# A change to a kernel

A Trainium2 kernel in raw Bass. Each change is traced through the code before it is run; then its result is given, and at the end why.

## The inputs

From the reference program:

~~~python
D_MODEL = 1024
BATCH = 1
SEQ = 256
DEPTH = 2
DEC_BATCH = 8
DEC_SEQ = 8
PAST_LEN = 2048
PAGE_SIZE = 128
D_MIX = D_MODEL
D_ATTN = D_MIX // 2
D_HG = D_MIX // 4
D_CONV = D_MIX - D_ATTN - D_HG
HEAD_DIM = 64
N_HEADS = D_ATTN // HEAD_DIM
N_KV_HEADS = 2
D_KV = N_KV_HEADS * HEAD_DIM
WINDOW = 128
ROPE_THETA = 10000.0
HG_DV = 64
HG_HEADS = D_HG // HG_DV
HG_DK = 64
D_FORGET = HG_HEADS * HG_DK
HG_CHUNK = 64
CONV_WIDTH = 3
D_IN = D_ATTN + 2 * D_KV + 2 * D_FORGET + 2 * D_HG + 3 * D_CONV
D_FF = 2816
FFN_RES_WEIGHT = 0.5
N_SUB = 3
RMS_EPS = 1e-6
NEG_BIG = -1e30
kernel_name = 'hymba_hgrn2_swa_conv_macaron_step'
F32 = jnp.float32
_drawn_inputs = setup_inputs
def setup_inputs(seed: int = 0) -> dict:
    key = jax.random.key(seed)
    ks = jax.random.split(key, 24)
    def nrm(k, shape, s):
        return jax.random.normal(k, shape, F32) * s
    win_buf = min(WINDOW, PAST_LEN)
    return {
        'x_prompt': nrm(ks[0], (BATCH, SEQ, D_MODEL), 1.0),
        'x_sample': nrm(ks[1], (DEC_BATCH, DEC_SEQ, D_MODEL), 1.0),
        'cache_k_win': nrm(ks[2], (DEPTH, DEC_BATCH, win_buf, N_KV_HEADS, HEAD_DIM), 1.0),
        'cache_v_win': nrm(ks[3], (DEPTH, DEC_BATCH, win_buf, N_KV_HEADS, HEAD_DIM), 1.0),
        'state_hgrn': nrm(ks[4], (DEPTH, DEC_BATCH, HG_HEADS, HG_DK, HG_DV), 0.5),
        'state_conv': nrm(ks[5], (DEPTH, DEC_BATCH, CONV_WIDTH - 1, D_CONV), 1.0),
        'c_prompt': nrm(ks[6], (BATCH, D_MODEL), 1.0),
        'c_sample': nrm(ks[7], (DEC_BATCH, D_MODEL), 1.0),
        'ada_w': nrm(ks[8], (DEPTH, D_MODEL, N_SUB * 3 * D_MODEL), 0.5 * D_MODEL ** -0.5),
        'ada_b': nrm(ks[9], (DEPTH, N_SUB * 3 * D_MODEL), 0.01),
        'norm_pre': 1.0 + nrm(ks[10], (DEPTH, N_SUB, D_MODEL), 0.05),
        'norm_post': 1.0 + nrm(ks[11], (DEPTH, N_SUB, D_MODEL), 0.05),
        'ffn_w_in': nrm(ks[12], (DEPTH, 2, D_MODEL, 2 * D_FF), D_MODEL ** -0.5),
        'ffn_w_out': nrm(ks[13], (DEPTH, 2, D_FF, D_MODEL), D_FF ** -0.5),
        'mix_w_in': nrm(ks[14], (DEPTH, D_MODEL, D_IN), D_MODEL ** -0.5),
        'mix_w_out': nrm(ks[15], (DEPTH, D_MIX, D_MODEL), D_MIX ** -0.5),
        'attn_sinks': nrm(ks[16], (DEPTH, N_HEADS), 0.5),
        'hgrn_lower_bounds': nrm(ks[17], (DEPTH, D_FORGET), 0.5),
        'hgrn_gnorm': 1.0 + nrm(ks[18], (DEPTH, HG_DV), 0.05),
        'conv_w': nrm(ks[19], (DEPTH, CONV_WIDTH, D_CONV), CONV_WIDTH ** -0.5),
    }
def setup_inputs(seed=0):
    import zlib
    import numpy as np
    out = dict(_drawn_inputs(seed))
    spreads = {}
    factors = {}
    for name, (base, spread) in spreads.items():
        noise = np.random.default_rng([zlib.crc32(name.encode()), seed]).standard_normal(out[name].shape)
        drawn = base * np.exp(spread * noise) if base else spread * noise
        out[name] = __import__('jax').numpy.asarray(drawn.astype(out[name].dtype))
    for name, factor in factors.items():
        out[name] = (out[name] * factor).astype(out[name].dtype)
    return out
~~~

## The kernel

This version passes the check below. Parts that the changes do not touch are left out, as marked.

~~~python
from contextlib import ExitStack
import numpy as np
import concourse.bass as bass
from concourse import mybir
F32 = mybir.dt.float32
F32R = mybir.dt.float32r
ACT = mybir.ActivationFunctionType
ALU = mybir.AluOpType
AX = mybir.AxisListType
P = 128
D = 1024
KT = D // P
DEPTH = 2
TP, NB, TS = 256, 8, 8
T = TP + NB * TS
NS = 1 + NB
DFF = 2816
FT = DFF // P
NH, NKV, HD, WIN = 8, 2, 64, 128
NG = NH // NKV
# ... lines 21 to 26 left out
IT_IN, IT_OUT, IT_MI, IT_MO = 11, 4, 5, 2
W_IN, W_OUT = KT * 256, (FT // 2) * 256
OFF_F0I = 0
OFF_F0O = OFF_F0I + IT_IN
OFF_MI = OFF_F0O + IT_OUT
OFF_MO = OFF_MI + IT_MI
OFF_F1I = OFF_MO + IT_MO
OFF_F1O = OFF_F1I + IT_IN
ITS = OFF_F1O + IT_OUT
# ... lines 36 to 42 left out
AT_GAP, AT_OUT, AT_FFN = {0: 16, 2: 40, 3: 56}, 24, {2: 32, 3: 48}
# ... lines 44 to 51 left out
Z_F, Z_Q, Z_I, Z_K, Z_V, Z_A, Z_CC, Z_CH, Z_G, Z_B = 0, 2, 4, 6, 7, 8, 12, 14, 16, 18
# ... lines 53 to 55 left out
NL = len(LEVELS)
NLS = 4
CH = 64
USED = [l * ITS + o for l in range(DEPTH) for o in (OFF_F0O + IT_OUT - 1, OFF_MO + IT_MO - 1, OFF_F1O + IT_OUT - 1)]
C_ID, C_ROT, C_ONE, C_BD, C_SEL = 0, 128, 256, 384, 512
# ... lines 61 to 67 left out
NC_ = C_RS + T
R_AB, R_PRE, R_POST, R_SINK, R_SINKS, R_GN, R_CW = 0, 72, 96, 120, 128, 130, 131
NR = 137
ACT_CHAIN = 7
POOL_CHAIN = 10
# ... lines 73 to 114 left out
def trunk(nc, A, O):
    ctx = ExitStack()
    with ctx:
        def sb(name, shape, dt=F32):
            return ctx.enter_context(nc.sbuf_tensor(name, shape, dt))
        def sem(name):
            return ctx.enter_context(nc.semaphore(name))
# ... lines 122 to 128 left out
        split = sb("split", [P, 4, W_OUT])
        ada = sb("ada", [P, 2, 1024])
        cst = sb("cst", [P, NC_])
# ... lines 132 to 145 left out
        dec = sb("dec", [P, 2, 12])
        mx = sb("mx1", [P, 20])
        den = sb("den", [P, 20])
        with ExitStack() as ffn_scope:
            hmh = ffn_scope.enter_context(nc.sbuf_tensor("hmh", [P, KT, T], F32R))
            hml = ffn_scope.enter_context(nc.sbuf_tensor("hml", [P, KT, T], F32R))
# ... lines 152 to 158 left out
        s0 = sb("s0", [P, 2, NB, 64])
        big = sb("big", [P, 4920])
        PS = ctx.enter_context(nc.psum_tensor("PS", [P, 8, 512], F32))
# ... lines 162 to 166 left out
        kk, bb, eb = yf[:, 0:640], yf[:, 640:1280], yf[:, 1280:1920]
# ... lines 168 to 174 left out
        ktok = kt_.rearrange("p (a b) -> p a b", a=3)
        LV = big[:, 0:3840].rearrange("p (l a t) -> p l (a t)", l=6, a=2)
        DS = tail[:, :, 0:512].rearrange("p s (c a v) -> p s c a v", c=2, a=2)
        vm = big[0:64, 1032:3080].rearrange("p (h b v) -> p h b v", h=4, b=NB)
        SC0 = big[:, 0:8 * 129].rearrange("p (h k) -> p h k", h=8)
        wt = [split[:, 2 * n:2 * n + 2, W_IN:W_OUT] for n in (0, 1)]
        SC1 = [w[:, :, 0:514].rearrange("p s (t k) -> p s t k", t=2) for w in wt]
        SS = [w[:, :, 514:707] for w in wt]
        va = big[:, 3860:4244].rearrange("p (a b) -> p a b", a=3)
        up = big[:, 4244:4920].rearrange("p (a t) -> p a t", a=2)
        PT = yf[:, 0:2048].rearrange("p (s t) -> p s t", s=4)
        qs = tail[:, 1, 512:768].rearrange("p (b r) -> p b r", b=NB)
        PT0 = sf[:, 0:1024].rearrange("p (s t) -> p s t", s=2)
        PC = yf[:, 2048:2560]
        PN = sf[0:64, 1536:2048]
        ident = cst[:, C_ID:C_ID + P]
        rotm = cst[:, C_ROT:C_ROT + P]
        ones = cst[:, C_ONE:C_ONE + P]
        bd = cst[:, C_BD:C_BD + P]
# ... lines 194 to 251 left out
        s_out = sem("s_out")
        s_st = sem("s_st")
        s_rt0 = sem("s_rt0")
        s_ach = sem("s_ach")
        s_dch = sem("s_dch")
        s_pch = sem("s_pch")
        s_held = sem("s_held")
        s_pch2 = sem("s_pch2")
# ... lines 260 to 266 stand in the diff
        MIN_ = A["m_in"].rearrange("l u p n -> (l u) p n")
        MOUT = A["m_out"].rearrange("l u p n -> (l u) p n")
        ADA = A["ada_w"]
        class Chain:
            def __init__(self, eng, s, per_layer):
                self.eng, self.s, self.per, self.base, self.n = eng, s, per_layer, 0, 0
            def mark(self, ins):
                self.n += 1
# ... lines 275 to 278 left out
            def link(self, ins):
                self.wait(self.mark(ins))
        def by_seq(t, k0, n):
            return t[:, k0:k0 + n, 1:NS].unsqueeze(3).to_broadcast([P, n, NB, TS])
        def seq(t):
            return t[:, :, TP:T].rearrange("p k (b t) -> p k b t", t=TS)
        def hold(eng):
            eng.sem_inc(s_held, 1)
        block = ctx.enter_context(nc.Block())
        @block.sync
        def _(sp):
            sp.dma_start(cT[:, :, 0:NS], A["c"]).then_inc(s_load, 16)
            sp.dma_start(cst[:, 0:C_COS], A["cst"][:, 0:C_COS]).then_inc(s_load, 16)
# ... lines 292 to 294 left out
            def piece(p):
                if HOMES[p] in taken:
                    sp.wait_ge(s_part, taken[HOMES[p]] + 2)
                taken[HOMES[p]] = p
                for half in (0, 1):
                    sp.dma_start(home(p)[half], ADA[p, :, 1024 * half:1024 * (half + 1)]).then_inc(s_ada[p % LANDS], 16)
            def weights(g, slot, src, width):
                sp.wait_ge(s_hi[slot], g + 1)
                sp.wait_ge(s_lo[slot], g + 1)
                sp.dma_start(raw[:, slot, 0:width], src).then_inc(s_raw[slot], 16)
# ... lines 305 to 309 left out
            def ffn_in(l, f, off):
                def both(it):
                    for slot in (0, 1):
                        weights(l * ITS + off + it, slot, WIN_[(l * 2 + f) * 2 * IT_IN + it * 2 + slot], W_IN)
                n = 3 * l + 2 * f
                if n == 0:
                    both(1)
                    sp.wait_ge(s_p0, 7)
                    piece(0)
                    sp.wait_ge(s_p0, 8)
                    for p in (1, 3, 5, 2):
                        piece(p)
                    for it in range(2, IT_IN):
                        both(it)
# ... lines 324 to 330 stand in the diff
                            piece(p)
                    if n == 3:
                        free_ffn((l - 1) * ITS + OFF_F1O + IT_OUT - 1, AT_GAP[2])
                    ahead = 8 if n in AT_FFN else 0
                    for it in range(1, ahead + 1):
                        piece(AT_FFN[n] + it - 1)
                        both(it)
                    hold(sp)
                    with sp.Fori(ahead + 1, IT_IN) as it:
                        both(it)
# ... lines 341 to 347 left out
            def ffn_out(l, f, off, p0):
                for it in range(IT_OUT):
                    for slot in (0, 1):
                        weights(l * ITS + off + it, slot, WOUT[(l * 2 + f) * 2 * IT_OUT + it * 2 + slot], W_OUT)
                    if it == 1 and p0 is not None:
                        sp.wait_ge(s_used[1], l * ITS + off + 1)
                        for p in range(p0, p0 + 3):
                            piece(p)
            for l in range(DEPTH):
                ffn_in(l, 0, OFF_F0I)
                ffn_out(l, 0, OFF_F0O, AT_GAP[3 * l])
                for it in range(IT_MI):
                    for slot in (0, 1):
                        weights(l * ITS + OFF_MI + it, slot, MIN_[l * 2 * IT_MI + it * 2 + slot], W_IN)
                    if it == 0:
                        free_ffn(l * ITS + OFF_F0O + IT_OUT - 1, AT_GAP[3 * l])
                        sp.wait_ge(s_part, AT_GAP[3 * l] + 9)
                        sp.dma_start(kc[:, :, 0:WIN], A["k"][l]).then_inc(s_cache, 16)
                        sp.dma_start(vc[:], A["v"][l]).then_inc(s_cache, 16)
                        sp.dma_start(s0[:], A["s"][l]).then_inc(s_cache, 16)
                def out_weights(it):
                    for slot in (0, 1):
                        weights(l * ITS + OFF_MO + it, slot, MOUT[l * 2 * IT_MO + it * 2 + slot], W_IN)
# ... lines 371 to 380 stand in the diff
                sp.wait_ge(ev["dss"], l + 1)
                for e in (0, 1):
                    sp.dma_start(O["sp"][l, e],
                                  DS[64 * e:64 * e + 64, 1, 1, :, 64 * e:64 * e + 64]).then_inc(s_st, 16)
                sp.wait_ge(ev["s0n"], l + 1)
                sp.dma_start(O["ss"][l], s0[:]).then_inc(s_out, 16)
                sp.wait_ge(ev["qk"], l + 1)
                sp.dma_start(O["kp"][l], z[:, Z_K, P:TP]).then_inc(s_out, 16)
                sp.dma_start(O["ks"][l], kc[:, :, TS:WIN + TS]).then_inc(s_out, 16)
                sp.dma_start(O["vp"][l], va[:, 1, :]).then_inc(s_out, 16)
                sp.dma_start(O["vs"][l, 0:WIN - TS], vc[TS:WIN, :, :]).then_inc(s_out, 16)
                sp.dma_start(O["vn"][l], va[0:64, 2, :]).then_inc(s_out, 16)
# ... lines 393 to 401 left out
        def _(pe):
            mm = nc.tensor.matmul
# ... lines 404 to 447 left out
            def y_stats(n, bank):
# ... lines 449 to 451 left out
                mm(PS[:, bank, 0:T], ones, sq[:, 1, :], start=False, stop=True).then_inc(s_pst, 1)
            def ffn_in(l, f, off):
                n = 3 * l + 2 * f
                def body(it, done=None, pieces=(), norm=None):
                    g = l * ITS + off + it
                    split_ready(0, g)
                    pe.wait_ge(s_gread, (2 * l + f) * IT_IN + it + 1)
# ... lines 459 to 464 left out
                    pe.wait_ge(s_uread, (2 * l + f) * IT_IN + it + 1)
# ... lines 466 to 483 left out
            def ffn_out(l, f, off):
                pe.wait_ge(s_hl, (2 * l + f) * IT_IN + (FT // 2 + 1) // 2 + 1)
                hold(pe)
                for it in range(IT_OUT):
                    g = l * ITS + off + it
                    bank = 2 * (it % 2)
                    if it == 0:
                        pe.wait_ge(s_gread, (2 * l + f + 1) * IT_IN + 1)
                    if it == 1:
                        pe.wait_ge(s_uread, (2 * l + f + 1) * IT_IN + 1)
# ... lines 494 to 533 left out
            def mixer(l):
# ... lines 535 to 537 left out
                def grams(n):
                    a, cp = groups[n]
                    bank = 2 - 2 * (n % 2)
# ... lines 541 to 543 left out
                    for i, lv in enumerate(LEVELS[:NL if cp < 2 else NLS]):
                        for c in members(cp):
                            for e in (0, 1):
                                rows = slice(64 * e, 64 * e + 64)
                                col = a * T + c * CH
# ... lines 549 to 558 left out
                def levels(n):
# ... lines 560 to 562 left out
                    top = NL if cp < 2 else NLS
                    for i in range(top):
                        for c in members(cp):
                            bank, col = place(a, c)
                            rows = slice(64 * (c % 2), 64 * (c % 2) + 64)
# ... lines 568 to 573 left out
                def unit(u):
                    if u:
                        pe.wait_ge(ev["un"], 6 * l + u)
                    hold(pe)
                    if u < 2:
                        rows = slice(64 * u, 64 * u + 64)
                        for b in range(NB):
                            q = qs[rows, b, :]
                            p0, c0 = 32 * (b % 4), 192 * (b // 4)
                            mm(PS[p0:p0 + 32, 6, c0:c0 + WIN], q, kc[rows, b, 0:WIN], start=True, stop=True)
                            last = mm(PS[p0:p0 + 32, 6, c0 + WIN:c0 + 192], q, kc[rows, :, WIN:WIN + TS],
                                      start=True, stop=True)
                    else:
                        n, s = (u - 2) // 2, (u - 2) % 2
                        rows = slice(64 * n, 64 * n + 64)
                        for t in (0, 1):
                            last = mm(PS[:, 6, t * 256:(t + 1) * 256], z[rows, Z_A + 2 * s + t, P:TP],
                                      z[rows, Z_K, 0:TP], start=True, stop=True)
                    last.then_inc(ev["us"], 1)
                pe.wait_ge(ev["kh"], l + 1)
                pe.wait_ge(ev["sn"], 3 * l + 3)
# ... lines 595 to 602 left out
                pe.wait_ge(ev["rp"], 3 * l + 3)
# ... lines 604 to 607 left out
                for n in range(6):
# ... lines 609 to 611 left out
                    if n == 4:
                        for c2 in (0, 1):
                            for b in (0, 1):
                                for c in (0, 1):
                                    rows = slice(64 * c, 64 * c + 64)
                                    last = mm(PS[:, 2 + c, c2 * 256 + b * P:c2 * 256 + (b + 1) * P],
                                              ktok[rows, c2, b * P:(b + 1) * P], vtok[rows, c2, b * P:(b + 1) * P],
                                              start=True, stop=True)
                        last.then_inc(ev["ds"], 1)
                    if n < 5:
                        unit(n + 1)
                for t in range(NG):
                    for n in (0, 1):
                        rows = slice(64 * n, 64 * n + 64)
# ... lines 626 to 631 stand in the diff
                for c in (1, 2, 3):
                    d = c - 1
                    for a in (0, 1):
                        bank, at = place(a, c)
                        last = mm(PS[:, bank, at:at + CH], DS[:, d // 2, d % 2, a, :],
# ... lines 637 to 719 stand in the diff
            def started(slot, k):
                if k == 0:
                    split_ready(slot, 0)
                pe.wait_ge(s_hml, k + 1)
                for t in (0, 1):
                    last = mm3(PS[:, 2 * slot + t, 0:T], slot, k * 256 + t * P, hmh[:, k, :], hml[:, k, :],
                               k == 0, k == KT - 1)
                if k == KT - 1:
# ... lines 728 to 754 left out
            for l in range(DEPTH):
# ... lines 756 to 759 left out
                for it in range(IT_MI):
# ... lines 761 to 773 left out
                    if it == 4:
                        pe.wait_ge(ev["sn"], 3 * l + 2)
# ... lines 776 to 782 left out
                    if it == 3:
                        pe.wait_ge(ev["sn"], 3 * l + 1)
                        rotated((Z_A + 1, Z_A + 2))
                mixer(l)
                for it in range(IT_MO):
                    g = l * ITS + OFF_MO + it
                    split_ready(0, g)
                    if it == 0:
                        pe.wait_ge(ev["mixl"], 4 * (l + 1))
# ... lines 792 to 807 left out
        def _(act):
            a_ = nc.scalar.activation
            ch = Chain(act, s_ach, ACT_CHAIN)
            def hi_split(slot, g, width):
                act.wait_ge(s_raw[slot], 16 * (g + 1))
                act.wait_ge(s_used[slot], g + 1)
                a_(WHI[:, slot, 0:width], raw[:, slot, 0:width], ACT.Copy).then_inc(s_hi[slot], 1)
            def ada_copy(c):
                act.wait_ge(s_part, PIECES * (c + 1) + 1)
                act.wait_ge(s_adt, c + 1)
                a_(adp[:], PS[:, 6 + c % 2, :], ACT.Copy).then_inc(s_adp, 1)
# ... lines 819 to 833 left out
            def feed(done, m, a, b):
# ... lines 835 to 839 left out
                a_(hmh[:, a:b, TP:T], sq[:, a:b, TP:T], ACT.Copy).then_inc(s_hmh, 1)
# ... lines 841 to 850 left out
            def squares(k, bank, pair_, m):
                n = pair_ // 4
                act.wait_ge(s_acc, pair_ + 1)
                if pair_ % 4 == 0:
                    act.wait_ge(ev["gs"], n + 2)
                if pair_ % 4 < 3:
                    a_(sq[:, 0:2, :], PS[:, bank:bank + 2, 0:T], ACT.Square).then_inc(s_sqd, 1)
                    gated(k, bank, m)
                else:
                    act.wait_ge(s_half, n + 1)
                    a_(sq[:, 0, :], PS[:, bank, 0:T], ACT.Square).then_inc(s_sqd, 1)
                    gated(k, bank, m)
                    act.wait_ge(s_used[1], USED[n] + 2)
                    a_(sq[:, 1, :], PS[:, bank + 1, 0:T], ACT.Square).then_inc(s_last, 1)
                gated(k + 1, bank + 1, m)
                return a_(y[:, k:k + 2, TP:T], PS[:, bank:bank + 2, TP:T], ACT.Copy)
            def ffn_in(l, f, off, turns):
                silu_set()
                def body(it, width):
# ... lines 870 to 879 left out
                    a_(hh[:, it * 2:it * 2 + 2, :], hf, ACT.Copy).then_inc(s_hh, 1)
# ... lines 881 to 894 left out
            def forget(l, it):
# ... lines 896 to 899 left out
                if it == 2:
                    act.wait_ge(ev["itp"], l + 1)
                    a_(vtok[:, 0:2, :], PS[:, 4, 0:512], ACT.Copy)
                    a_(vtok[0:64, 2, :], PS[0:64, 5, 0:256], ACT.Copy).then_inc(ev["it"], 1)
                    act.wait_ge(ev["d0"], 2 * l + 1)
                    a_(LV[:, 0:3, :], LV[:, 0:3, :], ACT.Exp).then_inc(ev["e0"], 1)
                    a_(eb, bb, ACT.Exp).then_inc(ev["eb"], 1)
# ... lines 907 to 911 left out
                if it == 4:
                    act.wait_ge(ev["vtp"], l + 1)
                    a_(va[:, 0:2, :], PS[:, 5, 0:256], ACT.Copy)
                    a_(va[0:64, 2, :], PS[0:64, 5, 256:384], ACT.Copy).then_inc(ev["vt"], 1)
            def mixer(l):
                def exps(tiles, at):
                    for i, t in enumerate(tiles):
                        last = a_(t, t, ACT.Exp, bias=mx[:, at + i:at + i + 1], accum_out=den[:, at + i:at + i + 1])
                    return last
                act.wait_ge(ev["ktp"], l + 1)
                a_(ktok[:, 0:2, :], PS[:, 4, 0:512], ACT.Copy)
# ... lines 923 to 964 stand in the diff
            silu_set()
            a_(cT[:, :, 0:NS], cT[:, :, 0:NS], ACT.Silu).then_inc(s_c, 1)
            act.wait_ge(ev["lbd"], 1)
            exp_set()
            a_(lbt[:, 0:DEPTH, :], lbt[:, 0:DEPTH, :], ACT.Exp).then_inc(ev["lbe"], 1)
            act.wait_ge(s_xin, 16)
            for k in range(KT):
                a_(sq[:, k, :], x[:, k, :], ACT.Square).then_inc(s_sqx, 1)
            hi_split(0, 0, W_IN)
# ... lines 974 to 977 left out
            def first_copy(k):
# ... lines 979 to 981 left out
                a_(adps[k % 2], PS[:, 6 + k % 2, 0:256], ACT.Copy).then_inc(s_a0, 1)
# ... lines 983 to 1044 left out
        def _(dve):
            v = nc.vector
            tt, ts, stt = v.tensor_tensor, v.tensor_scalar, v.scalar_tensor_tensor
            ch = Chain(dve, s_dch, 0)
            def lo_split(slot, g, width):
                dve.wait_ge(s_hi[slot], g + 2)
                tt(WLO[:, slot, 0:width], raw[:, slot, 0:width], WHI[:, slot, 0:width].bitcast(F32),
                   ALU.subtract).then_inc(s_lo[slot], 1)
            def mod_out(pair_):
                dve.wait_ge(s_adt, pair_ + 2)
                src = PS[:, 6 + pair_ % 2, :].rearrange("p (i g s) -> p g i s", i=4, g=4)
                for h in (0, 1):
# ... lines 1057 to 1060 left out
                    tt(out, src[:, 2 * h:2 * h + 2, :, 0:NS], b, ALU.add).then_inc(s_mod, 1)
# ... lines 1062 to 1071 left out
            def normed(a, b):
                tt(sq[:, a:b, :], x[:, a:b, :], rst[:].unsqueeze(1).to_broadcast([P, b - a, T]),
                   ALU.mult).then_inc(s_mt, 1)
            def samples(a, b):
                return sq[:, a:b, TP:T].rearrange("p k (b t) -> p k b t", t=TS)
            def shifted(done, m, a, b):
                dve.wait_ge(s_mt, done + 1)
                ch.link(tt(samples(a, b), samples(a, b), by_seq(mod[m], 16 + a, b - a), ALU.mult))
                tt(samples(a, b), samples(a, b), by_seq(mod[m], 8 + a, b - a), ALU.add).then_inc(s_ms, 1)
# ... lines 1081 to 1159 left out
            def ffn_out(l, f, off, m, sub, n):
# ... lines 1161 to 1165 left out
                if f == 0 or l < DEPTH - 1:
                    scale_ready(m, par).then_inc(ev["gs"], 1)
                else:
                    dve.sem_inc(ev["gs"], 1)
                dve.wait_ge(ev["gs"], n + 2)
# ... lines 1171 to 1182 left out
            def forget(l, it):
# ... lines 1184 to 1203 left out
                if it in (1, 2):
# ... lines 1205 to 1212 left out
                    stt(w, w, -1.0, w, ALU.mult, ALU.min).then_inc(ev["d0"], 1)
# ... lines 1214 to 1223 left out
                if it == 3:
                    dve.wait_ge(ev["eb"], l + 1)
                    e3 = eb.rearrange("p (a t) -> p a t", a=2)
                    v.tensor_copy(dec[:, :, 0:4], e3[:, :, CH - 1:TP:CH])
                    v.tensor_copy(dec[:, :, 4:12], e3[:, :, TP + TS - 1:T:TS]).then_inc(ev["dec"], 1)
            def sines(l, r):
                w = 2 if r < 2 else 1
                dve.wait_ge(ev["rot"], 3 * l + r + 1)
                if r == 2:
                    dve.wait_ge(ev["rp"], 3 * l + 1)
                tt(tail[:, r % 2, 0:w * T].rearrange("p (n t) -> p n t", n=w), PS[:, 4:4 + w, 0:T],
                   sinT.unsqueeze(1).to_broadcast([P, w, T]), ALU.mult).then_inc(ev["sn"], 1)
            def mixer(l):
                def masked(n):
                    rows, w = (slice(0, P), NL) if n % 3 < 2 else (slice(0, 64), NLS)
# ... lines 1239 to 1241 left out
                    for e in (0, 1):
                        tt(am[n % 2][rows, e, 0:w * CH], PS[rows, 2 - 2 * (n % 2) + e, 0:w * CH], gram[rows, 0:w * CH],
                           ALU.mult).then_inc(ev["am"], 1)
                def unit(u):
                    dve.wait_ge(ev["us"], 6 * l + u + 1)
                    if u < 2:
                        stt(SS[u][:, :, 0:192], PS[:, 6, 0:384].rearrange("p (g k) -> p g k", g=2), SCALE,
                            msks, ALU.mult, ALU.add).then_inc(ev["un"], 1)
                    else:
                        n, s = (u - 2) // 2, (u - 2) % 2
                        stt(SC1[n][:, s, :, 0:256], PS[:, 6, :].rearrange("p (t k) -> p t k", t=2), SCALE,
                            mskp.unsqueeze(1).to_broadcast([P, 2, 256]), ALU.mult, ALU.add).then_inc(ev["un"], 1)
                def top(n):
                    dve.wait_ge(ev["un"], 6 * l + 2 * n + 4)
                    v.tensor_reduce(mx[:, 8 + 4 * n:12 + 4 * n].rearrange("p (s t) -> p s t", s=2), SC1[n], AX.X,
                                    ALU.max, negate=True).then_inc(ev["ex"], 1)
# ... lines 1258 to 1263 left out
                dve.wait_ge(ev["rp"], 3 * l + 3)
# ... lines 1265 to 1268 left out
                unit(1)
                dve.wait_ge(ev["un"], 6 * l + 2)
                for n in (0, 1):
                    last = v.tensor_reduce(mx[:, 16 + 2 * n:18 + 2 * n], SS[n], AX.X, ALU.max, negate=True)
                last.then_inc(ev["sex"], 1)
                masked(3)
                unit(2)
                masked(4)
                unit(3)
                masked(5)
# ... lines 1279 to 1295 stand in the diff
                        last = stt(d[:, a, :], b[:, a, :], dec[:, a, c:c + 1], d[:, a, :], ALU.mult, ALU.add)
# ... lines 1297 to 1304 stand in the diff
                    stt(SC0[:, 4 * n:4 * n + 4, 0:P], PS[:, n, :].rearrange("p (h k) -> p h k", h=4), SCALE,
                        mskp[:, 128:256].unsqueeze(1).to_broadcast([P, 4, P]), ALU.mult, ALU.add)\
                        .then_inc(ev["scd"], 1)
                dve.wait_ge(ev["scd"], 2 * (l + 1))
                v.tensor_reduce(mx[:, 0:8], SC0, AX.X, ALU.max, negate=True).then_inc(ev["ex"], 1)
                dve.wait_ge(ev["obk"], l + 1)
# ... lines 1311 to 1324 stand in the diff
                    last = tt(s0[:, a], s0[:, a], PS[:, 2 + a, :].rearrange("p (b v) -> p b v", v=64), ALU.add)
                last.then_inc(ev["s0n"], 1)
                dve.wait_ge(ev["exd"], 4 * l + 4)
                ch.link(v.reciprocal(den[:, 0:8], den[:, 0:8]))
                tt(SC0[:, :, 0:P], SC0[:, :, 0:P], den[:, 0:8].unsqueeze(2).to_broadcast([P, 8, P]),
                   ALU.mult).then_inc(ev["exn"], 1)
                zo, zr = z[:, Z_Q:Z_Q + 2, :], z[:, Z_I:Z_I + 2, :]
                dve.wait_ge(ev["orr"], l + 1)
                ch.link(stt(zo, zo, par[:, R_GN:R_GN + 1], zr, ALU.mult, ALU.mult))
                tt(zo, zo, z[:, Z_G:Z_G + 2, :], ALU.mult).then_inc(ev["og"], 1)
# ... lines 1335 to 1351 stand in the diff
            for d in range(1, DEPTH):
                ch2.link(tt(lbt[:, 2, :], lbt[:, 2, :], lb2[:, d, :], ALU.max))
            tt(lbt[:, 0:DEPTH, :], lb2[:], lbt[:, 2:3, :].to_broadcast([P, DEPTH, 2]), ALU.subtract)\
                .then_inc(ev["lbd"], 1)
            dve.wait_ge(ev["lbe"], 1)
            ch2.link(v.tensor_copy(lbt[:, 2, :], lbt[:, 0, :]))
            for d in range(1, DEPTH):
                ch2.link(tt(lbt[:, 2, :], lbt[:, 2, :], lbt[:, d, :], ALU.add))
            ch2.link(v.reciprocal(lbt[:, 3, :], lbt[:, 2, :]))
            ch2.link(tt(lbt[:, 0:DEPTH, :], lbt[:, 0:DEPTH, :], lbt[:, 3:4, :].to_broadcast([P, DEPTH, 2]), ALU.mult))
            ch2.link(v.tensor_copy(lbt[:, 2, :], lbt[:, 0, :]))
# ... lines 1363 to 1366 left out
            dve.sem_inc(ev["gs"], 1)
            for l in range(DEPTH):
# ... lines 1369 to 1403 left out
                scale_ready(1, par).then_inc(ev["gs"], 1)
                dve.wait_ge(ev["gs"], 3 * l + 3)
# ... lines 1406 to 1423 left out
        def _(pool):
            g_ = nc.gpsimd
            tt = g_.tensor_tensor
            ch = Chain(pool, s_pch, POOL_CHAIN)
# ... lines 1428 to 1430 left out
            g_.memset(cT[:, :, NS:32], 0.0).then_inc(ev["kvo"], 1)
            pool.wait_ge(s_xin, 16)
            pool.sem_inc(s_x, KT)
            def gates(n, m, pairs):
                for i in pairs:
                    pool.wait_ge(s_sqp, 4 * n + i + 2)
                    ys = y[:, 2 * i:2 * i + 2, TP:T].rearrange("p k (b t) -> p k b t", t=TS)
                    tt(ys, ys, by_seq(mod[m], 2 * i, 2), ALU.mult).then_inc(s_ys, 1)
            def conv(l):
                zc, zh, zb = (z[:, a:a + 2, :] for a in (Z_CC, Z_CH, Z_B))
                def rows(t, start, width):
# ... lines 1442 to 1463 left out
                tt(zc, zc, zb, ALU.mult).then_inc(ev["cv"], 1)
            pool.wait_ge(s_ada[0], 32)
            pool.dma_start(cst[:, C_COS:NC_], A["cst"][:, C_COS:NC_]).then_inc(s_late, 16)
            pool.dma_start(cpv[:], A["cprev"]).then_inc(s_late, 16)
            for l in range(DEPTH):
# ... lines 1469 to 1478 left out
                for r, (t0, t1, step) in enumerate(((Z_K, Z_A + 1, 2), (Z_A + 1, Z_A + 3, 1), (Z_A + 3, Z_A + 4, 1))):
# ... lines 1480 to 1483 left out
                    pool.wait_ge(ev["sn"], 3 * l + r + 1)
                    tt(zr, zr, tail[:, r % 2, 0:w * T].rearrange("p (n t) -> p n t", n=w),
                       ALU.add).then_inc(ev["rp"], 1)
                    if r == 0:
                        pool.wait_ge(ev["ends"], l + 1)
                        tt(zf1, zf1, kk, ALU.mult).then_inc(ev["kh"], 1)
                pool.wait_ge(ev["rp"], 3 * l + 3)
                g_.tensor_copy(kc[:, :, WIN:WIN + TS], z[:, Z_K, TP:T].rearrange("p (b t) -> p b t", t=TS))
                g_.tensor_copy(qs.rearrange("p b (a t) -> p a b t", t=TS),
                               z[:, Z_A:Z_A + 4, TP:T].rearrange("p k (b t) -> p k b t", t=TS)).then_inc(ev["qk"], 1)
                pool.wait_ge(ev["dec"], l + 1)
                tt(eb, eb, z[:, Z_Q:Z_Q + 2, :].rearrange("p a t -> p (a t)"), ALU.mult).then_inc(ev["ebq"], 1)
                conv(l)
                pool.wait_ge(ev["gr"], 6 * (l + 1))
                for h in range(4):
# ... lines 1499 to 1504 stand in the diff
                last.then_inc(ev["sd"], 1)
                gates(3 * l + 1, 1, range(4))
                gates(3 * l + 2, 2, range(4))
                assert ch.n == POOL_CHAIN, ch.n
def laid_out(i):
    c = np.ascontiguousarray
    def cols(a):
        a = a.reshape(*a.shape[:-1], a.shape[-1] // P, P)
        return np.moveaxis(a, (-1, -2), (0, 1))
    x = np.concatenate([i["x_prompt"][0], i["x_sample"].reshape(NB * TS, D)])
# ... lines 1515 to 1527 left out
    at = 0
# ... lines 1529 to 1536 left out
    rows = np.concatenate([heads, 512 + np.arange(512)])
# ... lines 1538 to 1590 left out
~~~

## The check

Each version is built for the chip and then run in the instruction-level simulator with its race detector on. The run must end, and the outputs must be finite and agree with the reference within bounds. A version can fail by a data race, a semaphore race, a deadlock, NaN or inf, wrong values, a read of memory that it has not written, or a refusal by the build. The simulator fills memory that was never written with NaN and refuses most reads of bytes that still belong to an earlier tile.

## Change 1, to the kernel above

~~~diff
--- before.py
+++ after.py
@@ -260,7 +260,7 @@
         ev = {}
         for n in ("e f g b d0 e0 z0 ends eb kh0 kh itp it ktp kt gr am ds dss obk oev osq ost orr og oh "
                   "lv us un vm dsm s0n rot qk vtp vt sc scd ex exn pt ptd pv pvd ss ssd sex sexn spt sptd spv spvd "
-                  "cv cst mixl kvo exd at lbd lbe gs sc0 ob sn rp ssd2 sd ebq dec").split():
+                  "cv cst mixl kvo exd at lbd lbe gs sc0 ob sn rp ssd2 sd ebq dec dsr rcs rch pnd").split():
             ev[n] = sem("e_" + n)
         WIN_ = A["w_in"].rearrange("l f u p n -> (l f u) p n")
         WOUT = A["w_out"].rearrange("l f u p n -> (l f u) p n")
@@ -324,7 +324,8 @@
                         for p in {2: (7, 4, 9), 3: (6,), 4: (8,)}.get(it, (it + 5,)):
                             piece(p)
                 else:
-                    both(0)
+                    if n != 2:
+                        both(0)
                     if n == 2:
                         sp.wait_ge(s_used[1], l * ITS + OFF_MO + IT_MO + 1)
                         for p in range(AT_OUT + 5, AT_OUT + len(OUT_GAP)):
@@ -371,10 +372,15 @@
                 out_weights(0)
                 sp.wait_ge(ev["sc0"], l + 1)
                 out_weights(1)
+                first_in = l * ITS + OFF_F1I
                 if l == 0:
                     sp.wait_ge(ev["mixl"], 4 * (l + 1))
-                    for p in range(AT_OUT, AT_OUT + 5):
+                    for p in range(AT_OUT, AT_OUT + 3):
                         piece(p)
+                    weights(first_in, 0, WIN_[(l * 2 + 1) * 2 * IT_IN], W_IN)
+                    for p in range(AT_OUT + 3, AT_OUT + 5):
+                        piece(p)
+                    weights(first_in, 1, WIN_[(l * 2 + 1) * 2 * IT_IN + 1], W_IN)
                 sp.wait_ge(ev["cv"], l + 1)
                 sp.wait_ge(ev["vt"], l + 1)
                 sp.wait_ge(s_cache, 48 * (l + 1))
@@ -626,6 +632,24 @@
                         last = mm(PS[:, n, t * P:(t + 1) * P], z[rows, Z_A + t, 0:P], z[rows, Z_K, 0:P],
                                   start=True, stop=True)
                 last.then_inc(ev["sc0"], 1)
+                pe.wait_ge(ev["vm"], l + 1)
+                pe.wait_ge(ev["dsr"], l + 1)
+                hold(pe)
+                for a in (0, 1):
+                    for e in (0, 1):
+                        h = 2 * a + e
+                        last = mm(PS[64 * e:64 * e + 64, 2 + a, :], ktok[0:64, 2, 64 * h:64 * h + 64],
+                                  vm[:, h].rearrange("p b v -> p (b v)"), start=True, stop=True)
+                last.then_inc(ev["dsm"], 1)
+                pe.wait_ge(ev["sexn"], 2 * (l + 1))
+                pe.wait_ge(ev["un"], 6 * (l + 1))
+                hold(pe)
+                for n in (0, 1):
+                    for g in (0, 1):
+                        c0 = (2 * n + g) * P
+                        nc.tensor.transpose(PS[:, 7, c0:c0 + P], SS[n][:, g, 0:WIN], ident)
+                        last = nc.tensor.transpose(PS[0:64, 6, c0:c0 + P], SS[n][:, g, WIN:192], ident)
+                last.then_inc(ev["pt"], 1)
                 pe.wait_ge(ev["ebq"], l + 1)
                 pe.wait_ge(ev["dss"], l + 1)
                 hold(pe)
@@ -637,83 +661,72 @@
                                   eb[:, a * T + c * CH:a * T + (c + 1) * CH], start=False, stop=True,
                                   skip_group_check=True)
                 last.then_inc(ev["ob"], 1)
-                pe.wait_ge(ev["un"], 6 * (l + 1))
+                pe.wait_ge(ev["pnd"], l + 1)
                 hold(pe)
                 for a in (0, 1):
                     for b in range(NB):
                         for e in (0, 1):
                             rows = slice(64 * e, 64 * e + 64)
                             col = a * T + TP + TS * b
-                            last = mm(PS[rows, 6, a * 64 + TS * b:a * 64 + TS * (b + 1)], s0[rows, a, b, :],
+                            at = a * 64 + TS * b
+                            last = mm(PS[rows, 6, at:at + TS], s0[rows, a, b, :],
                                       eb[rows, col:col + TS], start=True, stop=True)
                 last.then_inc(ev["obk"], 1)
-                pe.wait_ge(ev["sexn"], 2 * (l + 1))
-                pe.wait_ge(ev["oev"], 2 * (l + 1))
-                pe.wait_ge(ev["scd"], 2 * l + 1)
-                for n in (0, 1):
-                    for g in (0, 1):
-                        c0 = (2 * n + g) * P
-                        nc.tensor.transpose(PS[:, 6, c0:c0 + P], SS[n][:, g, 0:WIN], ident)
-                        last = nc.tensor.transpose(PS[0:64, 0, c0:c0 + P], SS[n][:, g, WIN:192], ident)
-                last.then_inc(ev["pt"], 1)
-                pe.wait_ge(ev["osq"], l + 1)
-                for a in (0, 1):
-                    last = mm(PS[:, 4 + a, 0:T], bd, z[:, Z_I + a, :], start=True, stop=True)
-                last.then_inc(ev["ost"], 1)
-                pe.wait_ge(ev["vm"], l + 1)
-                hold(pe)
-                for a in (0, 1):
-                    for e in (0, 1):
-                        h = 2 * a + e
-                        last = mm(PS[64 * e:64 * e + 64, 2 + a, :], ktok[0:64, 2, 64 * h:64 * h + 64],
-                                  vm[:, h].rearrange("p b v -> p (b v)"), start=True, stop=True)
-                last.then_inc(ev["dsm"], 1)
-                pe.wait_ge(ev["ptd"], 4 * l + 1)
-                hold(pe)
-                for n in (0, 1):
+                def blocks(n, bank):
+                    pe.wait_ge(ev["ssd"], 2 * l + n + 1)
+                    hold(pe)
+                    for kb in (0, 1):
+                        for t in range(NG):
+                            last = nc.tensor.transpose(PS[:, bank + kb, t * P:(t + 1) * P],
+                                                       SC1[n][:, t // 2, t % 2, kb * P:(kb + 1) * P], ident)
+                    last.then_inc(ev["pt"], 1)
+                def cached(n):
                     rows = slice(64 * n, 64 * n + 64)
                     mm(PS[rows, 6, 0:256], va[0:64, 2, rows], PN[:, 256 * n:256 * (n + 1)], start=True, stop=True)
                     for b in range(NB):
                         c0 = (b // 4) * P + 32 * (b % 4)
                         last = mm(PS[rows, 6, c0:c0 + 32], vc[:, b, rows], PC[:, 256 * n + c0:256 * n + c0 + 32],
                                   start=False, stop=True, skip_group_check=True)
-                last.then_inc(ev["pv"], 1)
+                    return last
+                pe.wait_ge(ev["scd"], 2 * (l + 1))
+                blocks(0, 0)
+                pe.wait_ge(ev["ptd"], 4 * l + 1)
+                pe.wait_ge(ev["oev"], 2 * (l + 1))
+                hold(pe)
+                cached(0)
+                pe.wait_ge(ev["osq"], l + 1)
+                for a in (0, 1):
+                    last = mm(PS[:, 4 + a, 0:T], bd, z[:, Z_I + a, :], start=True, stop=True)
+                last.then_inc(ev["ost"], 1)
+                cached(1).then_inc(ev["pv"], 1)
+                pe.wait_ge(ev["s0n"], l + 1)
+                blocks(1, 2)
                 pe.wait_ge(ev["exn"], l + 1)
-                pe.wait_ge(ev["scd"], 2 * (l + 1))
+                pe.wait_ge(ev["orr"], l + 1)
                 for n in (0, 1):
                     for t in range(NG):
-                        last = nc.tensor.transpose(PS[:, n, t * P:(t + 1) * P], SC0[:, NG * n + t, 0:P], ident)
+                        last = nc.tensor.transpose(PS[:, 4 + n, t * P:(t + 1) * P], SC0[:, NG * n + t, 0:P], ident)
                 last.then_inc(ev["pt"], 1)
-                pe.wait_ge(ev["ssd"], 2 * (l + 1))
-                pe.wait_ge(ev["s0n"], l + 1)
-                pe.wait_ge(ev["orr"], l + 1)
-                for s in range(4):
-                    kb, n = s // 2, s % 2
-                    for t in range(NG):
-                        last = nc.tensor.transpose(PS[:, 2 + s, t * P:(t + 1) * P],
-                                                   SC1[n][:, t // 2, t % 2, kb * P:(kb + 1) * P], ident)
-                    if n:
-                        last.then_inc(ev["pt"], 1)
+                pe.wait_ge(ev["ptd"], 4 * l + 3)
+                pe.wait_ge(ev["mixl"], 4 * l + 2)
+                hold(pe)
+                for n in (0, 1):
+                    for kb in (0, 1):
+                        last = mm(PS[64 * n:64 * n + 64, 6, :], va[:, kb, 64 * n:64 * n + 64], PT[:, 2 * n + kb, :],
+                                  start=(kb == 0), stop=(kb == 1))
+                last.then_inc(ev["pv"], 1)
+                pe.wait_ge(ev["ptd"], 4 * l + 4)
+                hold(pe)
+                for n in (0, 1):
+                    last = mm(PS[64 * n:64 * n + 64, 7, :], va[:, 0, 64 * n:64 * n + 64], PT0[:, n, :],
+                              start=True, stop=True)
+                last.then_inc(ev["pv"], 1)
                 split_ready(0, l * ITS + OFF_MO)
-                pe.wait_ge(ev["ptd"], 4 * l + 2)
-                pe.wait_ge(ev["mixl"], 4 * l + 2)
+                pe.wait_ge(ev["mixl"], 4 * l + 3)
                 hold(pe)
                 for t in (0, 1):
                     for k in range(4, KT):
                         mm3(PS[:, t, 0:T], 0, k * 256 + t * P, hmh[:, k, :], hml[:, k, :], k == 4, False)
-                pe.wait_ge(ev["mixl"], 4 * l + 3)
-                hold(pe)
-                for n in (0, 1):
-                    last = mm(PS[64 * n:64 * n + 64, 6, :], va[:, 0, 64 * n:64 * n + 64], PT0[:, n, :],
-                              start=True, stop=True)
-                last.then_inc(ev["pv"], 1)
-                pe.wait_ge(ev["ptd"], 4 * l + 4)
-                hold(pe)
-                for n in (0, 1):
-                    for kb in (0, 1):
-                        last = mm(PS[64 * n:64 * n + 64, 2, :], va[:, kb, 64 * n:64 * n + 64], PT[:, 2 * kb + n, :],
-                                  start=(kb == 0), stop=(kb == 1))
-                last.then_inc(ev["pv"], 1)
             pe.wait_ge(s_c, 1)
             pe.wait_ge(s_load, 16 * 4)
             x_stats(0)
@@ -923,42 +936,43 @@
                 a_(ktok[0:64, 2, :], PS[0:64, 5, 0:256], ACT.Copy).then_inc(ev["kt"], 1)
                 act.wait_ge(ev["sex"], l + 1)
                 exps([SS[n][:, g, :] for n in (0, 1) for g in (0, 1)], 16).then_inc(ev["exd"], 1)
+                act.wait_ge(ev["cv"], l + 1)
+                a_(hmh[:, 6:8, :], z[:, Z_CC:Z_CC + 2, :], ACT.Copy).then_inc(ev["cst"], 1)
                 for n in (0, 1):
                     act.wait_ge(ev["ex"], 3 * l + n + 1)
                     exps([SC1[n][:, t // 2, t % 2, :] for t in range(4)], 8 + 4 * n).then_inc(ev["exd"], 1)
-                act.wait_ge(ev["ex"], 3 * l + 3)
-                exps([SC0[:, h, :] for h in range(4)], 0)
+                act.wait_ge(ev["pt"], 4 * l + 1)
+                a_(PN, PS[0:64, 6, :], ACT.Copy).then_inc(ev["pnd"], 1)
+                a_(PC, PS[:, 7, :], ACT.Copy).then_inc(ev["ptd"], 1)
                 act.wait_ge(ev["ob"], l + 1)
                 o4 = z[:, Z_Q:Z_Q + 2, :].rearrange("p a (c t) -> p a c t", t=CH)
                 a_(o4[:, :, 0:5:2, :], PS[:, 4, 0:6 * CH].rearrange("p (a c t) -> p a c t", a=2, c=3), ACT.Copy)
                 a_(o4[:, :, 1:4:2, :], PS[:, 5, 0:4 * CH].rearrange("p (a c t) -> p a c t", a=2, c=2),
                    ACT.Copy).then_inc(ev["oev"], 1)
+                act.wait_ge(ev["ex"], 3 * l + 3)
+                exps([SC0[:, h, :] for h in range(4)], 0)
                 act.wait_ge(ev["oev"], 2 * (l + 1))
                 a_(z[:, Z_I:Z_I + 2, :], z[:, Z_Q:Z_Q + 2, :], ACT.Square).then_inc(ev["osq"], 1)
                 exps([SC0[:, h, :] for h in range(4, 8)], 4).then_inc(ev["exd"], 1)
-                act.wait_ge(ev["pt"], 4 * l + 1)
-                a_(PC, PS[:, 6, :], ACT.Copy)
-                a_(PN, PS[0:64, 0, :], ACT.Copy).then_inc(ev["ptd"], 1)
                 act.wait_ge(ev["ost"], l + 1)
                 ch.link(a_(z[:, Z_I:Z_I + 2, :], PS[:, 4:6, 0:T], ACT.Ln, bias=EPS, scale=1.0 / HD))
                 a_(z[:, Z_I:Z_I + 2, :], z[:, Z_I:Z_I + 2, :], ACT.Exp, scale=-0.5).then_inc(ev["orr"], 1)
-                act.wait_ge(ev["cv"], l + 1)
-                a_(hmh[:, 6:8, :], z[:, Z_CC:Z_CC + 2, :], ACT.Copy).then_inc(ev["cst"], 1)
+                act.wait_ge(ev["pt"], 4 * l + 2)
+                a_(PT[:, 0:2, :], PS[:, 0:2, :], ACT.Copy).then_inc(ev["ptd"], 1)
                 act.wait_ge(ev["pv"], 3 * l + 1)
                 for a in range(4):
                     last = a_(hmh[:, a, TP:T].rearrange("p (b t) -> p b t", t=TS),
                               PS[:, 6, 0:256].rearrange("p (b a t) -> p a b t", a=4, t=TS)[:, a], ACT.Copy)
                 last.then_inc(ev["pvd"], 1)
-                act.wait_ge(ev["pt"], 4 * l + 2)
-                a_(PT0, PS[:, 0:2, :], ACT.Copy).then_inc(ev["ptd"], 1)
+                act.wait_ge(ev["pt"], 4 * l + 3)
+                a_(PT[:, 2:4, :], PS[:, 2:4, :], ACT.Copy).then_inc(ev["ptd"], 1)
+                act.wait_ge(ev["pt"], 4 * l + 4)
+                a_(PT0, PS[:, 4:6, :], ACT.Copy).then_inc(ev["ptd"], 1)
                 act.wait_ge(ev["og"], l + 1)
                 a_(hmh[:, 4:6, :], z[:, Z_Q:Z_Q + 2, :], ACT.Copy).then_inc(ev["oh"], 1)
-                for i in (0, 1):
-                    act.wait_ge(ev["pt"], 4 * l + i + 3)
-                    a_(PT[:, 2 * i:2 * i + 2, :], PS[:, 2 * i + 2:2 * i + 4, :], ACT.Copy).then_inc(ev["ptd"], 1)
-                for blk in (0, 1):
-                    act.wait_ge(ev["pv"], 3 * l + blk + 2)
-                    a_(hmh[:, 0:4, blk * P:(blk + 1) * P], PS[:, (6, 2)[blk], :].rearrange("p (a t) -> p a t", a=4),
+                for blk, bank in ((1, 6), (0, 7)):
+                    act.wait_ge(ev["pv"], 3 * l + 3 - blk)
+                    a_(hmh[:, 0:4, blk * P:(blk + 1) * P], PS[:, bank, :].rearrange("p (a t) -> p a t", a=4),
                        ACT.Copy).then_inc(ev["pvd"], 1)
             act.wait_ge(s_load, 16 * 4)
             act.wait_ge(ev["kvo"], 1)
@@ -1279,17 +1293,18 @@
                 top(0)
                 unit(4)
                 dve.wait_ge(ev["exd"], 4 * l + 1)
-                ch.link(v.reciprocal(den[:, 16:20], den[:, 16:20]))
-                for n in (0, 1):
-                    tt(SS[n][:, :, 0:192], SS[n][:, :, 0:192],
-                       den[:, 16 + 2 * n:18 + 2 * n].unsqueeze(2).to_broadcast([P, 2, 192]),
-                       ALU.mult).then_inc(ev["sexn"], 1)
+                v.reciprocal(den[:, 16:20], den[:, 16:20]).then_inc(ev["rcs"], 1)
                 dve.wait_ge(ev["ds"], l + 1)
                 dve.wait_ge(ev["lv"], 6 * l + 5)
                 for c in (0, 1):
                     last = tt(DS[:, :, c], PS[:, 2 + c, :].rearrange("p (c a v) -> p c a v", c=2, a=2),
                               bd.unsqueeze(1).unsqueeze(1).to_broadcast([P, 2, 2, P]), ALU.mult)
-                ch.link(last)
+                last.then_inc(ev["dsr"], 1)
+                unit(5)
+                dve.wait_ge(ev["exd"], 4 * l + 2)
+                v.reciprocal(den[:, 8:12], den[:, 8:12]).then_inc(ev["rch"], 1)
+                top(1)
+                dve.wait_ge(ev["dsr"], l + 1)
                 for c in range(1, 4):
                     d, b = DS[:, c // 2, c % 2], DS[:, (c - 1) // 2, (c - 1) % 2]
                     for a in (0, 1):
@@ -1297,8 +1312,6 @@
                     if c < 3:
                         ch.link(last)
                 last.then_inc(ev["dss"], 1)
-                unit(5)
-                top(1)
                 dve.wait_ge(ev["sc0"], l + 1)
                 v.tensor_copy(SC0[:, :, 128:129], sink.unsqueeze(2))
                 for n in (0, 1):
@@ -1311,14 +1324,13 @@
                 dve.wait_ge(ev["oev"], 2 * l + 1)
                 o = z[:, Z_Q:Z_Q + 2, TP:T]
                 tt(o, o, PS[:, 6, 0:128].rearrange("p (a t) -> p a t", a=2), ALU.add).then_inc(ev["oev"], 1)
-                for n in (0, 1):
-                    dve.wait_ge(ev["exd"], 4 * l + n + 2)
-                    d = den[:, 8 + 4 * n:12 + 4 * n]
-                    ch.link(v.reciprocal(d, d))
-                    tt(SC1[n][:, :, :, 0:256], SC1[n][:, :, :, 0:256],
-                       d.rearrange("p (s t) -> p s t", s=2).unsqueeze(3).to_broadcast([P, 2, 2, 256]),
-                       ALU.mult).then_inc(ev["ssd"], 1)
-                lo_split(1, l * ITS + OFF_MO, W_IN)
+                dve.wait_ge(ev["exd"], 4 * l + 3)
+                d = den[:, 12:16]
+                ch.link(v.reciprocal(d, d))
+                dve.wait_ge(ev["ssd"], 2 * l + 1)
+                tt(SC1[1][:, :, :, 0:256], SC1[1][:, :, :, 0:256],
+                   d.rearrange("p (s t) -> p s t", s=2).unsqueeze(3).to_broadcast([P, 2, 2, 256]),
+                   ALU.mult).then_inc(ev["ssd"], 1)
                 dve.wait_ge(ev["dsm"], l + 1)
                 dve.wait_ge(ev["sd"], l + 1)
                 for a in (0, 1):
@@ -1335,17 +1347,18 @@
                 dve.wait_ge(ev["cst"], l + 1)
                 tt(hml[:, 6:8, :], z[:, Z_CC:Z_CC + 2, :], hmh[:, 6:8, :].bitcast(F32),
                    ALU.subtract).then_inc(ev["mixl"], 1)
+                dve.wait_ge(ev["pvd"], 3 * l + 1)
+                tt(seq(hml[:, 0:4, :]), PS[:, 6, 0:256].rearrange("p (b a t) -> p a b t", a=4, t=TS),
+                   seq(hmh[:, 0:4, :].bitcast(F32)), ALU.subtract).then_inc(ev["mixl"], 1)
                 dve.wait_ge(ev["oh"], l + 1)
                 dve.wait_ge(ev["og"], l + 1)
                 tt(hml[:, 4:6, :], zo, hmh[:, 4:6, :].bitcast(F32), ALU.subtract).then_inc(ev["mixl"], 1)
-                dve.wait_ge(ev["pvd"], 3 * l + 1)
-                tt(seq(hml[:, 0:4, :]), PS[:, 6, 0:256].rearrange("p (b a t) -> p a b t", a=4, t=TS),
-                   seq(hmh[:, 0:4, :].bitcast(F32)), ALU.subtract).then_inc(ev["mixl"], 1)
-                for blk in (0, 1):
-                    dve.wait_ge(ev["pvd"], 3 * l + blk + 2)
-                    last = tt(hml[:, 0:4, blk * P:(blk + 1) * P], PS[:, (6, 2)[blk], :].rearrange("p (a t) -> p a t", a=4),
+                for blk, bank in ((1, 6), (0, 7)):
+                    dve.wait_ge(ev["pvd"], 3 * l + 3 - blk)
+                    last = tt(hml[:, 0:4, blk * P:(blk + 1) * P], PS[:, bank, :].rearrange("p (a t) -> p a t", a=4),
                               hmh[:, 0:4, blk * P:(blk + 1) * P].bitcast(F32), ALU.subtract)
                 last.then_inc(ev["mixl"], 1)
+                lo_split(1, l * ITS + OFF_MO, W_IN)
             dve.wait_ge(s_load, 16 * 4)
             ch2 = Chain(dve, s_pch2, 0)
             ch2.link(v.tensor_copy(lbt[:, 2, :], lb2[:, 0, :]))
@@ -1499,6 +1512,15 @@
                     last = tt(vm[:, h], vtok[0:64, 2, 64 * h:64 * h + 64].unsqueeze(1).to_broadcast([64, NB, 64]),
                               seqm[0:64, :].unsqueeze(2).to_broadcast([64, NB, 64]), ALU.mult)
                 last.then_inc(ev["vm"], 1)
+                pool.wait_ge(ev["rcs"], l + 1)
+                for n in (0, 1):
+                    tt(SS[n][:, :, 0:192], SS[n][:, :, 0:192],
+                       den[:, 16 + 2 * n:18 + 2 * n].unsqueeze(2).to_broadcast([P, 2, 192]),
+                       ALU.mult).then_inc(ev["sexn"], 1)
+                pool.wait_ge(ev["rch"], l + 1)
+                tt(SC1[0][:, :, :, 0:256], SC1[0][:, :, :, 0:256],
+                   den[:, 8:12].rearrange("p (s t) -> p s t", s=2).unsqueeze(3).to_broadcast([P, 2, 2, 256]),
+                   ALU.mult).then_inc(ev["ssd"], 1)
                 pool.wait_ge(ev["obk"], l + 1)
                 for a in (0, 1):
                     last = tt(s0[:, a], s0[:, a], dec[:, a, 4:12].unsqueeze(2).to_broadcast([P, NB, 64]), ALU.mult)
~~~

### Trace

1. The diff in order.
- `ev` gains `dsr rcs rch pnd`.
- SP skips `both(0)` for n=2. In layer 0 it loads those two weight tiles among pieces 24 to 28, before the stores.
- PE moves `dsm` (banks 2,3) and the SS transposes (banks 7,6) ahead of `ob`. `obk` waits `pnd`. `blocks(0,0)` and `blocks(1,2)` replace the SC1 transposes, SC0 transposes go to banks 4,5, and pv goes to banks 6 and 7.
- ACT reorders its copies, and `cst` comes early.
- DVE gives SS and SC1[0] scaling to Pool, moves `unit(5)`/`top(1)` before the DS recurrence, reorders `mixl`, and puts `lo_split(1, MO)` last.
- Pool gains three multiplies in SBUF.

2. New semaphores. `dsr`, `rcs`, `rch` and `pnd` each rise once per layer from one engine and are waited at l+1. No missing name is visible. The Pool operands SS, SC1[0] and den are all SBUF, so the PSUM ban on GpSimd is not met.

3. Counts per layer.
- `pt`: SS, blocks(0), blocks(1), SC0 = 4, waited at 4l+1..4l+4.
- `ptd`: PC, PT[0:2], PT[2:4], PT0 = 4.
- `pv`: cached(1), PT product, PT0 product = 3.
- `exd`: SS, SC1[0], SC1[1], SC0 = 4.
- `mixl`: conv, samples, hgrn, attention = 4.
- In layer 1, `ptd` 4l+3 = 7 means the PT[2:4] copy. All agree.

4. Can `ssd` be met by either engine? Pool increments for SC1[0]. DVE runs `dve.wait_ge(ev["ssd"], 2 * l + 1)` before its own multiply, so value 2l+1 is always Pool's. `oev` keeps ACT first, with DVE waiting 2l+1. No semaphore race here.

5. Pool's new reads. ACT exps on SS end in `exd` 4l+1. DVE waits it, takes the reciprocal of den[16:20] and raises `rcs`; Pool waits. For SC1[0] the path is `exd` 4l+2, reciprocal of den[8:12], `rch`. DVE's later den[12:16] and ACT's den[0:8] are other bytes. `top(0)`'s read of SC1[0] precedes ACT's exp through `ex`. Ordered.

6. DVE's recurrence loses `ch.link(last)`. Both DS writes come before `last.then_inc(ev["dsr"], 1)`, and DVE waits `dsr` l+1 before reading d and b. VectorE is strict FIFO, so the last op's completion covers the first. The links at c=1,2 remain.

7. Banks 2,3. `ds` is read by DVE into DS, then `dsr`; PE waits `dsr` and `vm` and writes `dsm`. DVE reads it for s0 and raises `s0n`; PE waits `s0n` before `blocks(1, 2)`. ACT copies after `pt` 4l+3. Later output matmuls follow `mixl`. Closed by these waits.

8. Bank 6. `unit(5)` is read before `un` 6(l+1), which PE awaits before the SS transposes. ACT copies PN and raises `pnd`, and `obk` writes after it. DVE reads and raises `oev` 2(l+1), waited before `cached(0)`. ACT copies samples and raises `pvd`; DVE reads and raises `mixl` 4l+2; PE waits that before the PT product. The bank has a full chain.

9. Bank 7. Transposes write it, ACT's PC copy raises `ptd` 4l+1, and PT0's product comes after `ptd` 4l+4. ACT and DVE read it later under `pv`/`pvd` 3l+3. Modulation uses banks 6+c%2 before the mixer. The printed `mod_out` is a DVE read on the queue that produces `un`, so that part is behind PE; the calls of the ACT copies of that phase fall in left-out lines.

10. Banks 0,1 and 4,5. `scd` 2(l+1) frees 0,1 for blocks(0); ACT copies before `ptd` 4l+2, and `mm3` comes after `ptd` 4l+4. Banks 4,5: `ob` is evacuated before `osq`, then `ost`, Ln, `orr`, and PE waits `orr` before the SC0 transposes.

11. Does earlier data overwrite a live alias? PT[:, 0:2] is yf 0:1024, and PT[:, 2:4] is 1024:2048, including eb at 1280:1920. eb is last read by `obk`, before any block transpose on PE, and PE matmuls complete in program order. PC is yf 2048:2560, PN sf 1536:2048. Both are written after `pt` 4l+1, which follows `levels`, `ds` and `dsm` on PE. What now falls after them (`ob`, `obk`) reads DS, eb and s0, none in those ranges. The addresses of `am` and `vtok` are left out, but PE's reads of them are past by then, and Pool's vtok read ends at `vm`, which PE awaited.

12. Are indices right? blocks(n) puts kb in bank+kb, so PT[:, 2n+kb] is head group n, key block kb. The product uses `PT[:, 2 * n + kb, :]`, start at kb 0, stop at kb 1. Consumers pair `(1, 6), (0, 7)` with 3l+3-blk: 3l+2 for block 1, 3l+3 for block 0. The `mm3` over k 4..7 waits `mixl` 4l+3, now conv, samples, hgrn: all needed hml rows are written.

13. Cycle check. DVE waits `exd` 4l+2 before `top(1)`; ACT needs `cv` and `ex` 3l+1 for it, both available. ACT waits `ex` 3l+2, then `pt` 4l+1. PE needs `vm`, `dsr`, `sexn`, `un`, none needing a later ACT step. `obk` needs `pnd`; DVE waits `obk` only after `scd`. DVE waits `ssd` 2l+1 from Pool, which needs only `rch`. PE waits `exn`; DVE needs `exd` 4l+4, produced after `osq` without `ost`. ACT waits `pv` 3l+1 before `pt` 4l+3, matching PE's cached(1) before blocks(1). ACT's `og` comes after PT0, and DVE's `og` needs only `orr`. No cycle.

14. `cst` early writes hmh[:, 6:8] while MI might read it? ACT has waited `sex`, downstream of mixer units that PE issues after all MI matmuls. In-order PE completion closes it.

15. SP. `lo_split(1, MO)` is now after the last `mixl`, so `out_weights(1)` slot 1 blocks until then, and the stores follow. No printed mixer wait uses `s_out` or `s_st`. In layer 0, `weights(first_in, 0)` waits hi/lo[0] at g+1, so MO tile 1 must be split, before pieces 27 and 28. Its raw tile 0 was already requested. Whether PE or DVE needs piece 27 before that split lies in the left-out MO loop. The loads cover raw columns 0:2048, clear of the 768-column tails. n=2 alone skips `both(0)`, and only l=0, f=1 has n=2, so each tile loads once.

16. `hold` counts change, but no printed line waits `s_held`. The ACT and Pool `link` counts are untouched, so `POOL_CHAIN` still holds.

17. Weighing: every printed chain closes. The riskiest new access is `obk` writing bank 6 after the moved transposes, closed by `pnd`; the remaining doubt is SP's order around pieces 27 and 28. A pass is the forecast.

Verdict before the run: it passes the check (chance of passing: 77 in 100).

### Result

The version passed the check. It also gave the right result on a Trainium2 chip.

## Why change 1 passed

A near version failed with a data race:

~~~text
PsumBankConflict: PSUM bank conflict (core 0): Activation READ(PS) and the earlier PE WRITE(PS) both use PSUM bank 5, partitions 0-31, and nothing orders them: the earlier instruction is PE instruction #2631 and engine Activation is only synchronized with PE instructions through #2620.
Prior Instruction I-3664 :  PE Matmult out=[dt.float32@PS_set+2856:[[4096, 64], [1, 8]]] in=[dt.float32@y_set+1576:[[2560, 64], [1, 8]], dt.float32@s0_set+320:[[1024, 64], [1, 64]]] start_tensor_calc=True stop_tensor_calc=True tile_size=(64, 64) tile_position=(0, 0) 
[cut]
~~~

From that version to this one (the hunks that bear on the fault; one other is left out):

~~~diff
--- before.py
+++ after.py
@@ -662,4 +662,5 @@
                                   skip_group_check=True)
                 last.then_inc(ev["ob"], 1)
+                pe.wait_ge(ev["pnd"], l + 1)
                 hold(pe)
                 for a in (0, 1):
@@ -668,7 +669,7 @@
                             rows = slice(64 * e, 64 * e + 64)
                             col = a * T + TP + TS * b
-                            at = 256 + a * 64 + TS * b
-                            last = mm(PS[rows, 5, at:at + TS], s0[rows, a, b, :],
-                                      eb[rows, col:col + TS], start=True, stop=True, skip_group_check=True)
+                            at = a * 64 + TS * b
+                            last = mm(PS[rows, 6, at:at + TS], s0[rows, a, b, :],
+                                      eb[rows, col:col + TS], start=True, stop=True)
                 last.then_inc(ev["obk"], 1)
                 def blocks(n, bank):
@@ -691,4 +692,5 @@
                 blocks(0, 0)
                 pe.wait_ge(ev["ptd"], 4 * l + 1)
+                pe.wait_ge(ev["oev"], 2 * (l + 1))
                 hold(pe)
                 cached(0)
@@ -941,6 +943,6 @@
                     exps([SC1[n][:, t // 2, t % 2, :] for t in range(4)], 8 + 4 * n).then_inc(ev["exd"], 1)
                 act.wait_ge(ev["pt"], 4 * l + 1)
-                a_(PC, PS[:, 7, :], ACT.Copy)
-                a_(PN, PS[0:64, 6, :], ACT.Copy).then_inc(ev["ptd"], 1)
+                a_(PN, PS[0:64, 6, :], ACT.Copy).then_inc(ev["pnd"], 1)
+                a_(PC, PS[:, 7, :], ACT.Copy).then_inc(ev["ptd"], 1)
                 act.wait_ge(ev["ob"], l + 1)
                 o4 = z[:, Z_Q:Z_Q + 2, :].rearrange("p a (c t) -> p a c t", t=CH)
@@ -1322,5 +1324,5 @@
                 dve.wait_ge(ev["oev"], 2 * l + 1)
                 o = z[:, Z_Q:Z_Q + 2, TP:T]
-                tt(o, o, PS[:, 5, 256:384].rearrange("p (a t) -> p a t", a=2), ALU.add).then_inc(ev["oev"], 1)
+                tt(o, o, PS[:, 6, 0:128].rearrange("p (a t) -> p a t", a=2), ALU.add).then_inc(ev["oev"], 1)
                 dve.wait_ge(ev["exd"], 4 * l + 3)
                 d = den[:, 12:16]
~~~

The easiest place to break is the `obk` product. As before the change, it follows `ob` in PE's queue. ACT may then still be copying `PS[:, 4, ...]` and `PS[:, 5, ...]`, for which it waits only for `ob` and not for `obk`. The near version wrote `obk` to `PS[rows, 5, at:at + TS]` with `at = 256 + a * 64 + TS * b`. The message's offset 2856 is 2560 + 296: bank 5, a=0, b=5, matching `s0_set+320` (5 × 64). ACT's wait reached PE #2620, likely the end of `ob`, and the write was #2631. The reader was likely the bank 5 copy of `0:4 * CH`. Those columns are disjoint from 256 upward, but the Trainium skill's PSUM page says that two engines collide by bank and 32-partition quadrant, not by address. The message applies the same rule.

This version writes bank 6, columns 0:128. Three PE waits order that bank up to `cached(0)`. `pe.wait_ge(ev["un"], 6 * (l + 1))` puts the transposes after DVE's `unit(5)` read. `pe.wait_ge(ev["pnd"], l + 1)` puts `obk` after ACT's PN copy. `pe.wait_ge(ev["oev"], 2 * (l + 1))` holds `cached(0)` until DVE has added the `obk` result. Dropping either of the last two alone was not run.

The trace in hindsight. The forecast was right. Step 8 decided it: it follows bank 6 through `un`, `pnd`, `oev`, `pvd` and `mixl`. Step 10 follows banks 4 and 5 but does not remark that `obk` must keep out of them while ACT copies. Step 9 rested on left-out calls of the ACT modulation copies for bank 7, step 11 on unprinted addresses of `am` and `vtok`, and step 15 on the left-out MO loop and on the unprinted definition of the tails. The pass settles step 15's doubt about pieces 27 and 28: the run ended with the right values, in the simulator and on the chip.

To carry over. When a matmul can run during an evacuation by another engine, compare PSUM banks and quadrants rather than columns. If it is moved to another bank, check both the wait for that bank's last reader and the wait before its next writer.
